# A change to a kernel

A Trainium2 kernel in raw Bass. Each change is traced through the code before it is run; then its result is given, and at the end why.

## The inputs

From the reference program:

~~~python
D_MODEL = 1024
BATCH = 1
SEQ = 1024
DEPTH = 1
DEC_BATCH = 8
DEC_SEQ = 8
PAST_LEN = 2048
PAGE_SIZE = 128
MIX_WIDTH = D_MODEL
DA_WIDTH = MIX_WIDTH // 2
DA_HEAD_DIM = 64
DA_HEADS = DA_WIDTH // (2 * DA_HEAD_DIM)
HG_WIDTH = MIX_WIDTH - DA_WIDTH
HG_EXPAND = 128
HG_HEADS = HG_WIDTH // HG_EXPAND
HG_DV = HG_WIDTH // HG_HEADS
HG_CHUNK = 64
Q_BLOCK = 128
N_GROUPS = 4
EXPERTS_PER_GROUP = 4
N_EXPERTS = N_GROUPS * EXPERTS_PER_GROUP
TOP_K_INNER = 2
EXPERT_FF = D_MODEL // 4
IN_COLS = 3 * DA_WIDTH + 4 * HG_WIDTH
EPS = 1e-6
NEG_INF = -1e30
kernel_name = "hymba_diffattn_hgrn2_hiermoe_step"
~~~

The reference program's inputs, by name, type and shape:

~~~text
x_prompt: float32 [1, 1024, 1024]
x_sample: float32 [8, 8, 1024]
cache_k: float32 [1, 160, 128, 4, 128]
cache_v: float32 [1, 160, 128, 4, 128]
state_hgrn: float32 [1, 8, 4, 128, 128]
page_table: int32 [8, 16]
norm1_w: float32 [1, 1024]
w_in: float32 [1, 1024, 3584]
q_norm_w: float32 [1, 64]
k_norm_w: float32 [1, 64]
lambda_q1: float32 [1, 64]
lambda_k1: float32 [1, 64]
lambda_q2: float32 [1, 64]
lambda_k2: float32 [1, 64]
subln_w: float32 [1, 128]
hg_lb: float32 [2, 512]
hg_norm_w: float32 [1, 128]
w_out: float32 [1, 1024, 1024]
norm2_w: float32 [1, 1024]
w_router_grp: float32 [1, 1024, 4]
b_router_grp: float32 [1, 4]
w_router_exp: float32 [1, 1024, 16]
b_router_exp: float32 [1, 16]
w_gate: float32 [1, 16, 1024, 256]
w_up: float32 [1, 16, 1024, 256]
w_down: float32 [1, 16, 256, 1024]
~~~

## The kernel

This version passes the check below. Parts that the changes do not touch are left out, as marked.

~~~python
from contextlib import ExitStack
import concourse.bass as bass
from concourse import mybir
F32 = mybir.dt.float32
F32R = mybir.dt.float32r
I32 = mybir.dt.int32
U8 = mybir.dt.uint8
ALU = mybir.AluOpType
ACT = mybir.ActivationFunctionType
AX = mybir.AxisListType
D = 1024
KD = D // 128
SEQ = 1024
NT = SEQ // 128
DB, DS = 8, 8
NS = DB * DS
TOK = SEQ + NS
TILES = NT + 1
GROUPS = [(0, 384), (384, 384), (768, 320)]
HEADS = 4
# ... lines 21 to 29 left out
LEVELS = 7
# ... lines 31 to 38 left out
class Steps:
    def __init__(self, eng, sem):
        self.eng, self.sem, self.n, self.turn, self.per = eng, sem, 0, 0, 0
# ... lines 42 to 44 left out
    def wait(self):
        self.eng.wait_ge(self.sem, self.turn * self.per + self.n)
    def begin(self, turn, per):
        self.turn, self.per, self.start = turn, per, self.n
    def end(self, turns):
        assert self.n - self.start == self.per, (self.n - self.start, self.per)
        self.n = self.start + turns * self.per
        self.turn, self.per = 0, 0
# ... lines 53 to 56 left out
def build(nc, a, out):
    with ExitStack() as ctx:
        m = Named()
        sb = lambda n, s, dt=F32: ctx.enter_context(nc.sbuf_tensor(n, s, dt))
        m.ident = sb("ident", [128, 128])
        m.ones = sb("ones", [128, 128])
        m.halves = sb("halves", [128, 128])
        m.causal = sb("causal", [128, 128])
        m.eps = sb("eps", [128, 1])
# ... lines 66 to 74 left out
        m.mixT = sb("mixT", [128, KD, TOK])
        m.qbd = sb("qbd", [128, HEADS, DB, 32])
        m.kS = sb("kS", [128, HEADS, NS])
        m.hn_rows = nc.dram_tensor("hn_rows", (TOK, D), F32, kind="Internal").ap()
        m.slot_rows = nc.dram_tensor("slot_rows", (SLOTS * 128, 1), F32, kind="Internal").ap()
        m.expert_rows = nc.dram_tensor("expert_rows", (SLOTS * 128, D), F32, kind="Internal").ap()
        m.zT = nc.dram_tensor("zT", (3, HEADS, 128, TOK), F32, kind="Internal").ap()
        m.zi = nc.dram_tensor("zi", (HEADS, TOK, 128), F32, kind="Internal").ap()
        m.ps = ctx.enter_context(nc.psum_tensor("ps", [128, 8, 512], F32))
        m.z_stored, m.v_stored = (ctx.enter_context(nc.semaphore(n)) for n in ("z_stored", "v_stored"))
        with ExitStack() as early:
            m.xh = early.enter_context(nc.sbuf_tensor("xh", [128, KD, TOK], F32R))
            m.xl = early.enter_context(nc.sbuf_tensor("xl", [128, KD, TOK], F32R))
# ... lines 88 to 92 left out
        with ExitStack() as late:
            m.xT = late.enter_context(nc.sbuf_tensor("xT", [128, KD, TOK], F32))
# ... lines 95 to 107 left out
    sb = lambda n, s, dt=F32: ctx.enter_context(nc.sbuf_tensor(n, s, dt))
    made = []
    def sem(n):
        made.append(ctx.enter_context(nc.semaphore(n)))
        return made[-1]
    sem.made = made
# ... lines 114 to 119 left out
def norm_phase(nc, a, m):
    with ExitStack() as ctx:
        sb, sem = scope(nc, ctx)
# ... lines 123 to 160 left out
        def _(pool):
            step = Steps(pool, pool_step)
            for t, v in ((m.ident, 0.0), (m.ones, 1.0 / 128), (m.halves, 0.0), (m.causal, 0.0), (m.eps, EPS)):
# ... lines 164 to 172 left out
            step(pool.memset(m.halves[0:64, 0:64], 1.0 / 64))
            step.wait()
            step(pool.memset(m.halves[64:128, 64:128], 1.0 / 64))
            step.wait()
            pool.sem_inc(split, 2)
            def rest(t, u, n):
                pool.wait_ge(rounded, t + 1)
                tok = bass.ds(t * 128, n)
                pool.tensor_tensor(m.xl[:, :, tok], xt[:, u, :, 0:n], m.xh[:, :, tok], ALU.subtract).then_inc(split, 1)
            with pool.Fori(0, NT // 2) as j:
# ... lines 183 to 188 left out
        def _(sp):
            def load(t, u, free):
                if free is not None:
                    sp.wait_ge(xs_ready, free)
                n = 128 if not isinstance(t, int) or t < NT else NS
# ... lines 194 to 197 left out
            with nc.allow_non_contiguous_dma("small weight vectors"):
                for dst, src in SMALL:
                    sp.dma_start(dst, src).then_inc(w_in, 16)
            with sp.Fori(1, NT // 2) as j:
# ... lines 202 to 205 left out
        def _(act):
            step = Steps(act, act_step)
            def scale_tile(t, u, n, turn):
                act.wait_ge(x_in[u], turn * 16 + 16)
                step(act.activation(junk[0:n, :], xb[0:n, u, :], ACT.Square, accum_out=ss[0:n, u:u + 1]))
                step.wait()
                step(act.activation(rs[0:n, u:u + 1], ss[0:n, u:u + 1], ACT.Ln, scale=1.0 / D, bias=m.eps[0:n, :]))
                step.wait()
                step(act.activation(rs[0:n, u:u + 1], rs[0:n, u:u + 1], ACT.Exp, scale=-0.5))
                step.wait()
                if not isinstance(t, int) or t >= 2:
# ... lines 217 to 222 left out
            with act.Fori(1, NT // 2) as j:
                step.begin(j - 1, 6)
                for u in range(2):
                    scale_tile(j * 2 + u, u, 128, j)
                step.end(NT // 2 - 1)
            scale_tile(NT, 0, NS, NT // 2)
            act.wait_ge(small, 1)
            act.activation(dots[:, :], dots[:, :], ACT.Exp).then_inc(small_exp, 1)
            act.activation(hb[:, :, :], hb[:, :, :], ACT.Exp).then_inc(small_exp, 1)
        @block.tensor
        def _(pe):
            pe.wait_ge(pool_step, POOL_ALL)
            def transpose_tile(t, u, n):
                pe.wait_ge(xs_ready, t + 1)
                for b in range(2):
                    if not isinstance(t, int) or t >= 2:
# ... lines 239 to 246 left out
            with pe.Fori(1, NT // 2) as j:
# ... lines 248 to 251 left out
        def _(dve):
# ... lines 253 to 261 left out
            step(dve.tensor_reduce(dots[:, :], prod[:, :, :], AX.X, ALU.add))
# ... lines 263 to 266 left out
            def evacuate(t, u, n):
# ... lines 268 to 274 left out
                dve.tensor_copy(m.xh[:, :, bass.ds(t * 128, n)], xt[:, u, :, 0:n]).then_inc(rounded, 1)
            with dve.Fori(0, NT // 2) as j:
# ... lines 277 to 290 left out
def proj_phase(nc, a, out, m):
# ... lines 292 to 295 left out
    with ExitStack() as ctx:
        sb, sem = scope(nc, ctx)
# ... lines 298 to 314 left out
        def _(sp):
            with sp.Fori(0, HEADS) as t:
                for n in range(NC):
                    sp.wait_ge(w_ready, t * NC + n + 1)
                    sp.sem_inc(sp_gate, 1)
                    sp.dma_start(w[:, n, :, :], w_in_d[:, :, bass.ds(t * 128 + FIRST[n], 128)]).then_inc(w_in[n], 16)
                    if n == 1:
                        sp.wait_ge(wv_ready, t + 1)
                        sp.sem_inc(sp_gate, 1)
                        for j, c in enumerate(FIRST_V):
                            sp.dma_start(wv[:, :, j * 128:j * 128 + 128], w_in_d[:, :, bass.ds(t * 128 + c, 128)]).then_inc(wv_in, 16)
        @block.gpsimd
        def _(pool):
# ... lines 328 to 333 left out
            with pool.Fori(0, HEADS) as t:
# ... lines 335 to 339 left out
                pool.dma_start(m.zi[t, SEQ:TOK, :], vs[0:NS, NT, 128:256]).then_inc(v_stored, 16)
# ... lines 341 to 343 left out
        def _(pe):
            def project(t, n):
# ... lines 346 to 348 left out
                for k in range(KD):
                    for i, (left, right) in enumerate(((wh, m.xh), (wh, m.xl), (wl, m.xh))):
                        for g, (c0, w0) in enumerate(GROUPS):
                            ins = pe.matmul(m.ps[:, 3 * u + g, 0:w0], left[:, u, k, :], right[:, k, c0:c0 + w0],
                                            start=(k == 0 and i == 0), stop=(k == KD - 1 and i == 2))
                ins.then_inc(z_done, 1)
            def project_v(t, j):
                pe.wait_ge(v_read, t * TILES + j + (2 if j == 0 else 1))
                for k in range(KD):
                    for i, (left, right) in enumerate(((m.xh, wvh), (m.xh, wvl), (m.xl, wvh))):
                        ins = pe.matmul(m.ps[0:rows(j), 6 + j % 2, 0:256], left[:, k, cols(j)], right[:, k, :],
# ... lines 360 to 363 left out
            with pe.Fori(0, HEADS) as t:
# ... lines 365 to 370 left out
        def _(act):
# ... lines 372 to 375 left out
            def read(t, n):
                act.wait_ge(z_done, t * NC + n + 3)
                for g, (c0, w0) in enumerate(GROUPS):
                    dst = m.mixT[:, bass.ds(t + HEADS * n, 1), c0:c0 + w0].squeeze(1)
                    ins = act.activation(dst, m.ps[:, 3 * n + g, 0:w0], ACT.Copy)
                ins.then_inc(z_read, 1)
            act.sem_inc(z_read, 2)
            with act.Fori(0, HEADS) as t:
# ... lines 384 to 391 left out
        def _(dve):
# ... lines 393 to 398 left out
            with dve.Fori(0, HEADS) as t:
# ... lines 400 to 407 left out
def attention_phase(nc, a, out, m):
# ... lines 409 to 411 left out
    with ExitStack() as ctx:
        sb, sem = scope(nc, ctx)
        sq, sk, rq, rk, qT, kT = (sb(f"a_{n}", [128, TOK]) for n in ("sq", "sk", "rq", "rk", "qT", "kT"))
# ... lines 415 to 419 left out
        oT = sb("a_oT", [128, SEQ])
        so = sb("a_so", [128, SEQ])
        ro = sb("a_ro", [128, SEQ])
# ... lines 423 to 427 left out
        zs = sb("a_zs", [128, TOK])
# ... lines 429 to 438 left out
        q_ready, k_ready = sem("a_q_ready"), sem("a_k_ready")
# ... lines 440 to 442 left out
        scored, max_ready, exp_done = sem("a_scored"), sem("a_max_ready"), sem("a_exp_done")
        a_ready, at_done, at_ready, av_done = sem("a_a_ready"), sem("a_at_done"), sem("a_at_ready"), sem("a_av_done")
        o_squared, o_meaned, o_read, ro_ready = (sem(n) for n in ("a_o_squared", "a_o_meaned", "a_o_read", "a_ro_ready"))
        head_done = sem("a_head_done")
# ... lines 447 to 451 left out
        def _(sp):
# ... lines 453 to 456 left out
            with sp.Fori(0, HEADS) as h:
                def load_w(n):
                    sp.wait_ge(w_ready, h * NZ + n + 1)
                    sp.sem_inc(sp_gate, 1)
                    sp.dma_start(w[:, :, :], w_in_d[:, :, bass.ds(h * 128 + FIRST[n], 128)]).then_inc(w_in, 16)
                load_w(0)
                sp.wait_ge(o_squared, h + 1)
# ... lines 464 to 472 left out
        def _(pool):
# ... lines 474 to 477 left out
            with pool.Fori(0, HEADS) as h:
                pool.wait_ge(q_ready, h + 1)
                for mm in range(2):
                    o = m.qbd[64 * mm:64 * mm + 64, h, :, 8 * mm:8 * mm + 8]
                    i = qT[64 * mm:64 * mm + 64, SEQ:TOK].rearrange("p (b t) -> p b t", b=DB)
# ... lines 483 to 485 left out
                pool.tensor_copy(m.kS[:, h, :], kT[:, SEQ:TOK]).then_inc(saved, 1)
# ... lines 487 to 494 left out
        def _(pe):
            def mean(n, s, banks):
                for (c0, w0), b in zip(GROUPS, banks):
                    last = pe.matmul(m.ps[:, b, 0:w0], m.halves[:, :], s[:, c0:c0 + w0], start=True, stop=True)
                last.then_inc(meaned[n], 1)
            pe.sem_inc(at_done, 1)
            with pe.Fori(0, HEADS) as h:
                pe.wait_ge(o_read, h + 1)
# ... lines 503 to 511 left out
                def project(q):
# ... lines 513 to 516 left out
                    for k in range(KD):
                        for j, (left, right) in enumerate(((wh, m.xh), (wh, m.xl), (wl, m.xh))):
                            ins = pe.matmul(m.ps[:, 7, 0:w0], left[:, n % 2, k, :], right[:, k, c0:c0 + w0],
                                            start=(k == 0 and j == 0), stop=(k == KD - 1 and j == 2))
                    ins.then_inc(z_done, 1)
                def score(i):
                    L = (i + 1) * 128
                    for mm in range(2):
                        if i:
                            pe.wait_ge(exp_done, h * 16 + 2 * i - 1 + mm)
# ... lines 527 to 554 left out
                pe.wait_ge(o_squared, h + 1 + 1)
                for g in range(2):
                    last = pe.matmul(m.ps[:, g, :], m.ones[:, :], so[:, g * 512:g * 512 + 512], start=True, stop=True)
                last.then_inc(o_meaned, 1)
        @block.scalar
        def _(act):
            step = Steps(act, act_step)
            act.sem_inc(o_read, 1)
            act.sem_inc(o_squared, 1)
            act.sem_inc(z_read, 1)
            load_ln_exp(nc, act)
            with act.Fori(0, HEADS) as h:
                step.begin(h, 2)
                for n, s in enumerate((sq, sk)):
                    z = m.mixT[:, bass.ds(h + HEADS * n, 1), :].squeeze(1)
                    act.activation(s[:, :], z, ACT.Square).then_inc(squared[n], 1)
                for n, (rr, banks) in enumerate(((rq, (0, 1, 2)), (rk, (3, 4, 5)))):
                    act.wait_ge(meaned[n], h + 1)
                    for (c0, w0), b in zip(GROUPS, banks):
                        last = act.activation(rr[:, c0:c0 + w0], m.ps[:, b, 0:w0], ACT.Ln, bias=m.eps[:, :])
                    last.then_inc(ms_read[n], 1)
                    act.wait_ge(ms_read[n], h + 1)
                    act.activation(rr[:, :], rr[:, :], ACT.Exp, scale=-0.5).then_inc(r_ready[n], 1)
# ... lines 578 to 586 left out
                def read_o(g):
                    act.wait_ge(av_done, h * NT + 4 * g + 4)
                    step(act.activation(oT[:, g * 512:g * 512 + 512], m.ps[:, 6, :], ACT.Copy))
                    return act.activation(so[:, g * 512:g * 512 + 512], m.ps[:, 6, :], ACT.Square)
                round_w(0)
                def exps(i):
                    L = (i + 1) * 128
                    for mm in range(2):
                        act.wait_ge(max_ready, h * 16 + 2 * i + mm + 1)
                        act.activation(P[:, mm, 0:L], flat[:, 1024 * mm:1024 * mm + L], ACT.Exp,
                                       bias=nmx[:, mm:mm + 1], accum_out=l[:, mm:mm + 1]).then_inc(exp_done, 1)
                exps(0)
                for i in range(NT):
# ... lines 600 to 609 left out
                    if i == 3:
                        act.wait_ge(head_done, h + 1)
                        read_o(0).then_inc(half_read, 1)
                read_o(1).then_inc(o_squared, 1)
                read_unit(UNITS - 1)
                act.wait_ge(o_meaned, h + 1)
                for g in range(2):
                    last = act.activation(ro[:, g * 512:g * 512 + 512], m.ps[:, g, :], ACT.Ln, bias=m.eps[:, :])
                last.then_inc(o_read, 1)
                act.wait_ge(o_read, h + 1 + 1)
                act.activation(ro[:, :], ro[:, :], ACT.Exp, scale=-0.5).then_inc(ro_ready, 1)
                step.end(HEADS)
        @block.vector
        def _(dve):
            step = Steps(dve, dve_step)
            dve.sem_inc(head_done, 1)
            dve.sem_inc(w_ready, 1)
            with dve.Fori(0, HEADS) as h:
                step.begin(h, 42)
                dve.wait_ge(r_ready[0], h + 1)
                dve.wait_ge(saved, h * 3 + 1)
                zq, zk = (m.mixT[:, bass.ds(h + HEADS * n, 1), :].squeeze(1) for n in range(2))
                dve.scalar_tensor_tensor(qT[:, :], zq, m.qw[:, :], rq[:, :], ALU.mult, ALU.mult).then_inc(q_ready, 1)
# ... lines 633 to 639 left out
                def maxes(i):
                    L = (i + 1) * 128
                    for mm in range(2):
# ... lines 643 to 646 left out
                        dve.tensor_reduce(nmx[:, mm:mm + 1], flat[:, 1024 * mm:1024 * mm + L], AX.X, ALU.max,
# ... lines 648 to 653 left out
                for i in range(NT):
                    L = (i + 1) * 128
                    dve.wait_ge(exp_done, h * 16 + 2 * i + 2)
# ... lines 657 to 668 left out
                        rest_of_w(1 + i // 2)
                dve.wait_ge(ro_ready, h + 1)
                dve.scalar_tensor_tensor(m.mixT[:, h, 0:SEQ], oT[:, :], m.subw[:, :], ro[:, :],
# ... lines 672 to 677 stand in the diff
    PLACE = {"q": 0, "f": 1, "g": 2}
    with ExitStack() as ctx:
        sb, sem = scope(nc, ctx)
        z = {n: sb(f"h_z{n}", [128, TOK]) for n in ORDER}
        si = sb("h_si", [128, 128], I32)
        ti = sb("h_ti", [128, 128], I32)
        xi = sb("h_xi", [128, 128], I32)
        sh = sb("h_sh", [128, 128], I32)
        gt = sb("h_gt", [128, 128], I32)
# ... lines 687 to 696 stand in the diff
        eB = sb("h_eB", [128, NT + DB])
        S = sb("h_S", [128, NT + 1, 128])
        Ss = sb("h_Ss", [128, DB, 128])
        Sn = sb("h_Sn", [128, DB, 128])
        vblk = sb("h_vblk", [NS, DB, 128])
        z_in = {n: sem(f"h_z_in_{n}") for n in ORDER}
        v_in = sem("h_v_in")
        vblk_ready = sem("h_vblk_ready")
        sig = {n: sem(f"h_sigmoid_{n}") for n in ("f", "q", "g")}
        s_in, stored = sem("h_s_in"), sem("h_stored")
        f_ready, lf_ready, b_ready, q_ready, g_ready = (sem(f"h_{n}_ready") for n in ("f", "lf", "b", "q", "g"))
        sub_done, exp_done, x_ready, level_done, level_read = (sem(f"h_{n}") for n in (
            "sub_done", "exp_done", "x_ready", "level_done", "level_read"))
        kd_sub, kd_exp, eb_ready, ke_ready, qe_ready = (sem(f"h_{n}") for n in (
            "kd_sub", "kd_exp", "eb_ready", "ke_ready", "qe_ready"))
        ket_done, ket_ready, u_done, us_done, s_ready = (sem(f"h_{n}") for n in (
            "ket_done", "ket_ready", "u_done", "us_done", "s_ready"))
        at_zero, o_done, o_squared, o_meaned, o_read, ro_ready, head_done = (sem(f"h_{n}") for n in (
# ... lines 715 to 725 stand in the diff
            x = t[:, 0:wd].rearrange("p (n two c) -> p n two c", two=2, c=c)
            n = wd // (2 * c)
            return x[:, :, 0, :], x[:, :, 1, :], x[:, :, 0, c - 1:c].to_broadcast([128, n, c])
        @block.sync
        def _(sp):
            state = a.state_hgrn[0, :, :, :, :].rearrange("b h k v -> h k b v")
# ... lines 732 to 751 stand in the diff
            for s in old_sems:
                pool.sem_clear(s)
            pool.iota(si[:, :], [[0, 128]], base=0, channel_multiplier=1).then_inc(iota_done, 1)
            pool.iota(ti[:, :], [[1, 128]], base=0, channel_multiplier=0).then_inc(iota_done, 1)
            pool.memset(S[:, 0, :], 0.0).then_inc(iota_done, 1)
            pool.memset(keep[:, :], 1.0).then_inc(iota_done, 1)
# ... lines 758 to 783 stand in the diff
            with pe.Fori(0, HEADS) as h:
                pe.wait_ge(o_read, h + 1)
                pe.wait_ge(ke_ready, h + 1)
                for t in range(TILES):
                    last = pe.transpose(flat[0:rows(t), (3072 + t * 128 if t < NT else 2560):(3200 + t * 128 if t < NT else 2688)],
                                        kd[:, cols(t)], m.ident[:, :])
# ... lines 790 to 793 left out
                    last = pe.matmul(flat[:, 3072 + t * 128:3200 + t * 128], ket[:, t, :], v[:, t, :], start=True, stop=True)
                last.then_inc(u_done, 1)
                for lv in range(NL):
# ... lines 797 to 803 stand in the diff
                    if lv >= 2:
                        pe.wait_ge(level_read, h * NL + lv - 1)
                    for t in range(NT):
                        last = pe.matmul(flat[:, 1024 * u + t * 128:1024 * u + t * 128 + 128],
                                         left[:, cols(t)], right[:, cols(t)], start=True, stop=True)
                    if lv in SL:
                        last = pe.matmul(m.ps[0:NS, 4 + u, 0:NS], left[:, cols(NT)], right[:, cols(NT)], start=True, stop=True)
                    last.then_inc(level_done, 1)
                pe.wait_ge(level_read, h * NL + NL)
                pe.wait_ge(vblk_ready, h + 1)
                for n in range(2):
                    last = pe.matmul(m.ps[:, 4 + n, :], ket[0:NS, NT, :],
                                     vblk[:, 4 * n:4 * n + 4, :].rearrange("p b e -> p (b e)"), start=True, stop=True)
# ... lines 817 to 822 stand in the diff
                    pe.matmul(o, v[:, t, :], AT[:, t, :], start=False, stop=True)
                for n in range(DB):
                    pe.matmul(m.ps[:, 2, n * DS:n * DS + DS], Ss[:, n, :], qe[:, SEQ + n * DS:SEQ + n * DS + DS],
# ... lines 826 to 829 left out
                pe.wait_ge(o_squared, h + 1)
                for o, s0, n0 in ((3 * 512, 0, 512), (6 * 512, 512, 512), (7 * 512, 1024, NS)):
                    last = pe.matmul(flat[:, o:o + n0], m.ones[:, :], so[:, s0:s0 + n0], start=True, stop=True)
                last.then_inc(o_meaned, 1)
        @block.scalar
        def _(act):
# ... lines 836 to 851 stand in the diff
                act.activation(eB[:, 0:NT].unsqueeze(2), bp, ACT.Exp)
                act.activation(eB[:, NT:NT + DB].unsqueeze(2), bs, ACT.Exp)
# ... lines 854 to 875 stand in the diff
            dve.wait_ge(iota_done, 6)
            setup(dve.tensor_tensor(xi[:, :], si[:, :], ti[:, :], ALU.bitwise_xor))
            setup(dve.tensor_tensor(gt[:, :], ti[:, :], si[:, :], ALU.is_gt))
            setup(dve.tensor_tensor(mask[:, LEVELS, :], ti[:, :], si[:, :], ALU.is_equal))
# ... lines 880 to 884 left out
            for lv in range(LEVELS):
                setup(dve.tensor_scalar(sh[:, :], xi[:, :], lv, None, ALU.logical_shift_right))
                setup.wait()
                setup(dve.scalar_tensor_tensor(mask[:, lv, :], sh[:, :], 1, gt[:, :], ALU.is_equal, ALU.mult))
# ... lines 889 to 904 stand in the diff
                for c0, c1, c in ((0, SEQ, 128), (SEQ, TOK, DS)):
                    bv = b[:, c0:c1].rearrange("p (n c) -> p n c", c=c)
# ... lines 907 to 917 stand in the diff
                    dve.wait_ge(level_done, h * NL + lv + 1)
                    if lv:
                        dve.wait_ge(level_read, h * NL + lv)
# ... lines 921 to 924 left out
                        last = dve.copy_predicated(AT[:, 4 * g2:4 * g2 + 4, :], mk,
                                                   m.ps[:, 2 * u + g2, :].rearrange("p (t n) -> p t n", t=4))
# ... lines 927 to 948 stand in the diff
                for t in range(NT):
                    ins = dve.scalar_tensor_tensor(S[:, t + 1, :], S[:, t, :], eB[:, t:t + 1],
                                                   flat[:, 3072 + t * 128:3200 + t * 128], ALU.mult, ALU.add)
                    step(ins)
                    step.wait()
# ... lines 954 to 961 stand in the diff
                    step(dve.scalar_tensor_tensor(Sn[:, n, :], Ss[:, n, :], eB[:, NT + n:NT + n + 1],
# ... lines 963 to 974 stand in the diff
        sb, sem = scope(nc, ctx)
        pt = sb("d_pt", [1, DB * PAGES], I32)
# ... lines 977 to 1001 left out
        so = sb("d_so", [128, HEADS, NS])
        ro = sb("d_ro", [128, HEADS, NS])
# ... lines 1004 to 1009 left out
        qb_ready, scored, max_ready, exp_done, c_ready = (sem(f"d_{n}") for n in (
            "qb_ready", "scored", "max_ready", "exp_done", "c_ready"))
        pt_done, pt_ready, new_done, new_read = (sem(f"d_{n}") for n in ("pt_done", "pt_ready", "new_done", "new_read"))
        av_done, acc_ready, picked, o_ready = (sem(f"d_{n}") for n in ("av_done", "acc_ready", "picked", "o_ready"))
        o_squared, o_meaned, o_read, ro_ready = (sem(f"d_{n}") for n in ("o_squared", "o_meaned", "o_read", "ro_ready"))
# ... lines 1015 to 1022 left out
        def requests(eng, unit):
            unit(0, 0, None)
            with eng.Fori(0, DB // 2 - 1) as i:
# ... lines 1026 to 1029 left out
        def _(sp):
            sp.dma_start(pt[:, :], a.page_table.rearrange("(o b) n -> o (b n)", o=1)).then_inc(pt_in, 16)
            sp.wait_ge(pt_in, 16)
            def page_numbers(b, g):
                _, pages = nc.values_load_multi_w_load_instructions(
                    pt[0:1, bass.ds(b * PAGES + g * PG, PG)], engines=[mybir.EngineType.SP], min_val=0,
# ... lines 1036 to 1062 left out
            with sp.Fori(1, DB // 2) as i:
# ... lines 1064 to 1077 left out
        def _(pe):
# ... lines 1079 to 1093 left out
            def transpose_map(b, u, g):
                if g:
                    pe.wait_ge(pt_ready, b * NPG + g)
                else:
                    pe.wait_ge(exp_done, b + 1)
# ... lines 1099 to 1118 left out
            def unit(b, u, i):
                last = isinstance(b, int) and b == DB - 1
                pe.wait_ge(qb_ready, b + 1)
                if i is not None:
                    pe.wait_ge(exp_done, b)
# ... lines 1124 to 1159 left out
            pe.wait_ge(exp_done, DB)
# ... lines 1161 to 1166 left out
            pe.wait_ge(o_squared, 1)
            pe.matmul(m.ps[:, 0, 0:HEADS * NS], m.ones[:, :], so[:, :, :].rearrange("p h t -> p (h t)"),
                      start=True, stop=True).then_inc(o_meaned, 1)
        @block.scalar
        def _(act):
# ... lines 1172 to 1179 left out
            def unit(b, u, i):
# ... lines 1181 to 1185 left out
                act.activation(P[:, u, 0:KEYS], flat[:, 0:KEYS], ACT.Exp, bias=nmx[:, :], accum_out=l[:, 0:1])
                act.activation(P[:, u, KEYS:KEYS + DS], sN[:, :], ACT.Exp, bias=nmx[:, :],
                               accum_out=l[:, 1:2]).then_inc(exp_done, 1)
                if not (isinstance(b, int) and b == DB - 1):
# ... lines 1190 to 1195 left out
            act.activation(so[:, :, :], oS[:, :, :], ACT.Square).then_inc(o_squared, 1)
            act.wait_ge(o_meaned, 1)
            mean = m.ps[:, 0, 0:HEADS * NS].rearrange("p (h t) -> p h t", h=HEADS)
            act.activation(ro[:, :, :], mean, ACT.Ln, bias=m.eps[:, :]).then_inc(o_read, 1)
            act.wait_ge(o_read, 1)
            act.activation(ro[:, :, :], ro[:, :, :], ACT.Exp, scale=-0.5).then_inc(ro_ready, 1)
        @block.vector
        def _(dve):
# ... lines 1204 to 1218 left out
            def queries(b, u):
                dve.tensor_copy(kb[:, u, :, :], m.kS[:, :, bass.ds(b * DS, DS)])
                dve.tensor_copy(qb[:, u, :, :], m.qbd[:, :, bass.ds(b, 1), :].squeeze(2)).then_inc(qb_ready, 1)
# ... lines 1222 to 1230 left out
            def unit(b, u, i):
                last = isinstance(b, int) and b == DB - 1
# ... lines 1233 to 1245 left out
                step(dve.tensor_reduce(mx[:, 0:1], flat[:, 0:KEYS], AX.X, ALU.max))
                step(dve.tensor_reduce(mx[:, 1:2], sN[:, :], AX.X, ALU.max))
                step.wait()
                dve.tensor_reduce(nmx[:, :], mx[:, :], AX.X, ALU.max, negate=True).then_inc(max_ready, 1)
# ... lines 1250 to 1254 left out
                dve.wait_ge(exp_done, b + 1)
# ... lines 1256 to 1263 left out
            def place(b):
                dve.wait_ge(picked, b + 1)
                dve.tensor_copy(oS[:, :, bass.ds(b * DS, DS)], OT.rearrange("p (h t) -> p h t", h=HEADS)).then_inc(o_ready, 1)
# ... lines 1267 to 1269 left out
            with dve.Fori(0, DB // 2 - 1) as i:
                step.begin(i, 10)
                unit(i * 2 + 1, 1, i)
                unit(i * 2 + 2, 0, i)
                step.end(DB // 2 - 1)
# ... lines 1275 to 1281 left out
            dve.scalar_tensor_tensor(m.mixT[:, 0:HEADS, SEQ:TOK], oS[:, :, :], m.subw[:, :], ro[:, :, :],
                                     ALU.mult, ALU.mult)
def mix_phase(nc, a, m):
    NR = NG + NE
    with ExitStack() as ctx:
        sb, sem = scope(nc, ctx)
# ... lines 1288 to 1300 left out
        before = sb("m_before", [128, 128])
# ... lines 1302 to 1316 left out
        mixed, h_ready, squared, hs_ready, transposed, evacuated, routed, logits = (sem(f"m_{n}") for n in (
            "mixed", "h_ready", "squared", "hs_ready", "transposed", "evacuated", "routed", "logits"))
        act_step, dve_step, pool_step = sem("m_act_step"), sem("m_dve_step"), sem("m_pool_step")
        shifted, exp_done, v_diff, exp2_done = (sem(f"m_{n}") for n in ("shifted", "exp_done", "v_diff", "exp2_done"))
# ... lines 1321 to 1356 left out
        def _(pool):
# ... lines 1358 to 1377 left out
            for p in (m.pos1, m.pos2):
                for t in range(TILES):
                    n = rows(t)
                    pool.indirect_dma_start(m.slot_rows, bass.IndirectOffsetOnAxis(ap=p[0:n, t:t + 1], axis=0),
# ... lines 1382 to 1385 left out
        def _(pe):
            def project(t):
                u, n = t % 2, rows(t)
                for b in range(2):
# ... lines 1390 to 1393 left out
                    for k in range(KD):
                        ins = pe.matmul(m.ps[0:n, 2 * u + b, :], m.mixT[:, k, cols(t)], wo[:, k, b * 512:b * 512 + 512],
                                        start=(k == 0), stop=(k == KD - 1))
                    ins.then_inc(mixed, 1)
# ... lines 1398 to 1433 left out
        def _(act):
            load_ln_exp(nc, act)
            step = Steps(act, act_step)
            for t in range(TILES):
# ... lines 1438 to 1442 left out
                step(act.activation(hs[0:n, u, :], m.Y[0:n, t, :], ACT.Square, accum_out=ss[0:n, u:u + 1]))
                step.wait()
                step(act.activation(ss[0:n, u:u + 1], ss[0:n, u:u + 1], ACT.Ln, scale=1.0 / D, bias=m.eps[0:n, :]))
                step.wait()
                step(act.activation(ss[0:n, u:u + 1], ss[0:n, u:u + 1], ACT.Exp, scale=-0.5))
# ... lines 1448 to 1450 left out
            act.activation(t4[:, :, :], t4[:, :, :], ACT.Exp).then_inc(exp_done, 1)
            act.wait_ge(v_diff, 1)
            act.activation(w2[:, :], w2[:, :], ACT.Exp).then_inc(exp2_done, 1)
        @block.vector
        def _(dve):
            step = Steps(dve, dve_step)
            def add_x(t):
                u, n = t % 2, rows(t)
                dve.wait_ge(x_in[u], (t // 2 + 1) * 16)
                for b in range(2):
                    dve.wait_ge(mixed, 2 * t + b + 1)
# ... lines 1462 to 1483 left out
            def first_max(oh, x, mx):
                do(dve.tensor_reduce(mx[:, :], x, AX.X, ALU.max))
                do(dve.tensor_tensor(oh[:, :, :], x, wide(mx), ALU.is_equal))
                do(dve.tensor_tensor(oh[:, :, :], oh[:, :, :], place[:, :, :], ALU.mult))
                do(dve.tensor_reduce(tm[:, :], oh[:, :, :], AX.X, ALU.max))
# ... lines 1489 to 1493 left out
            dve.wait_ge(exp_done, 1)
            do(dve.tensor_reduce(gz[:, :], t4[:, :, :], AX.X, ALU.add))
# ... lines 1496 to 1498 left out
            do(dve.tensor_reduce(es[:, :, :], t16[:, :, :, :].rearrange("p t g e -> p t e g"), AX.X, ALU.add))
# ... lines 1500 to 1529 left out
            for n, (s, p) in enumerate(((sel1, m.pos1), (sel2, m.pos2))):
                do(dve.tensor_tensor(s[:, :, :], s[:, :, :], pos[:, :, :], ALU.mult))
                do(dve.tensor_reduce(posf[:, n, :], s[:, :, :], AX.X, ALU.add))
# ... lines 1533 to 1537 left out
            do(dve.tensor_reduce(ef[:, :], over[:, :, :], AX.X, ALU.add))
# ... lines 1539 to 1545 left out
def moe_phase(nc, a, out, m):
    FC = FF // 128
    EW = KD * 2 * FF
    with ExitStack() as ctx:
        sb, sem = scope(nc, ctx)
# ... lines 1551 to 1562 left out
        back = m.mixT[:, :, :].rearrange("p k t -> p (k t)")[:, 0:8 * D].rearrange("p (s j d) -> p s j d", s=4, j=TOP)
# ... lines 1564 to 1579 left out
        def _(sp):
# ... lines 1581 to 1587 left out
            def replace(e, r, turn):
                tiles = sp.value_load(m.cum[0:1, bass.ds(e - RING, 1)], min_val=0, max_val=SLOTS)
# ... lines 1590 to 1602 left out
        def _(pool):
            def gather(i, u, turn):
# ... lines 1605 to 1607 left out
                pool.tensor_copy(idx[:, u:u + 1], m.slot_tok[:, bass.ds(i, 1)]).then_inc(idx_ready, 1)
                pool.wait_ge(idx_ready, i + 1)
                pool.sem_inc(pool_gate, 1)
                pool.indirect_dma_start(xg[:, u, :], None, m.hn_rows,
                                        bass.IndirectOffsetOnAxis(ap=idx[:, u:u + 1], axis=0)).then_inc(x_in[u], 16)
# ... lines 1613 to 1619 left out
            for t in range(TILES):
# ... lines 1621 to 1623 left out
                for j, p in enumerate((m.pos1, m.pos2)):
                    pool.indirect_dma_start(back[0:n, s, j, :], None, m.expert_rows,
                                            bass.IndirectOffsetOnAxis(ap=p[0:n, t:t + 1], axis=0)).then_inc(back_in[s], 16)
# ... lines 1627 to 1704 left out
        def _(act):
# ... lines 1706 to 1732 left out
            for t in range(TILES):
                act.wait_ge(added, t + 1)
                dst = out.y_prompt[0, t * 128:t * 128 + 128, :] if t < NT else out.y_sample.rearrange("b t d -> (b t) d")
                act.dma_start(dst, m.Y[0:rows(t), t, :]).then_inc(y_stored, 16)
            act.wait_ge(y_stored, 16 * TILES)
        @block.vector
        def _(dve):
# ... lines 1740 to 1750 left out
            def right(i, u, turn_):
# ... lines 1752 to 1809 left out
~~~

## The check

Each version is built for the chip and then run in the instruction-level simulator with its race detector on. The run must end, and the outputs must be finite and agree with the reference within bounds. A version can fail by a data race, a semaphore race, a deadlock, NaN or inf, wrong values, a read of memory that it has not written, or a refusal by the build. The simulator fills memory that was never written with NaN and refuses most reads of bytes that still belong to an earlier tile.

## Change 1, to the kernel above

~~~diff
--- before.py
+++ after.py
@@ -672,6 +672,7 @@
                                          ALU.mult, ALU.mult).then_inc(head_done, 1)
                 step.end(HEADS)
 def hgrn_phase(nc, a, out, m):
+    RL = 4
     NL = LEVELS + 1
     SL = list(range(SAMPLE_LEVELS)) + [LEVELS]
     ORDER = ("f", "q", "g")
@@ -687,10 +688,10 @@
         mask = sb("h_mask", [128, NL, 128], U8)
         bmask = sb("h_bmask", [NS, DB])
         keep = sb("h_keep", [128, TOK])
-        q, g, f, kk, lf, b, eb, qe, kd, oT, so, ro = (sb(f"h_{n}", [128, TOK]) for n in (
-            "q", "g", "f", "kk", "lf", "b", "eb", "qe", "kd", "oT", "so", "ro"))
-        E = sb("h_E", [128, 2, TOK])
-        X = sb("h_X", [128, 2, TOK])
+        q, f, kk, lf, b, eb, qe, kd, oT, so, ro = (sb(f"h_{n}", [128, TOK]) for n in (
+            "q", "f", "kk", "lf", "b", "eb", "qe", "kd", "oT", "so", "ro"))
+        E = sb("h_E", [128, RL, TOK])
+        X = sb("h_X", [128, RL, TOK])
         AT = sb("h_AT", [128, TILES, 128])
         v = sb("h_v", [128, TILES, 128])
         ket = sb("h_ket", [128, TILES, 128])
@@ -715,11 +716,21 @@
             "at_zero", "o_done", "o_squared", "o_meaned", "o_read", "ro_ready", "head_done"))
         sp_gate = sem("h_sp_gate")
         gate, gate_pool = sem("h_gate"), sem("h_gate_pool")
-        mixed = sem("h_mixed")
         iota_done, setup_step, dve_step = sem("h_iota_done"), sem("h_setup_step"), sem("h_dve_step")
         old_sems, m.old_sems = m.old_sems, sem.made
         block = ctx.enter_context(nc.Block())
         flat = m.ps[:, :, :].rearrange("p b n -> p (b n)")
+        def heads(eng, prepare, head, steps=None, per=0):
+            prepare(0)
+            with eng.Fori(0, HEADS - 1) as h:
+                if steps:
+                    steps.begin(h, per)
+                head(h, lambda: prepare(h + 1))
+                if steps:
+                    steps.end(HEADS - 1)
+            head(HEADS - 1, lambda: None)
+        def gate_of(h):
+            return m.mixT[:, bass.ds(h + HEADS, 1), :].squeeze(1)
         def halves(t, lv):
             c = 1 << lv
             wd = TOK if lv < SAMPLE_LEVELS else SEQ
@@ -732,20 +743,22 @@
             new = out.hgrn_sample[0, :, :, :, :].rearrange("b h k v -> h k b v")
             zi = m.zi[:, 0:SEQ, :].rearrange("h (t p) e -> h p t e", p=128)
             sp.sem_inc(stored, 1)
-            with sp.Fori(0, HEADS) as h:
+            def load_z(h):
                 for n, used in (("f", sig["f"]), ("q", q_ready), ("g", g_ready)):
                     sp.wait_ge(used, h + 1)
                     sp.sem_inc(sp_gate, 1)
                     sp.dma_start(z[n][:, :], m.zT[PLACE[n], h, :, :]).then_inc(z_in[n], 16)
+            def head(h, load_next_z):
                 sp.wait_ge(o_done, h + 1)
                 sp.sem_inc(sp_gate, 1)
                 sp.dma_start(v[:, 0:NT, :], zi[h, :, :, :]).then_inc(v_in, 16)
                 sp.dma_start(v[0:NS, NT, :], m.zi[h, SEQ:TOK, :]).then_inc(v_in, 16)
-                sp.wait_ge(head_done, h + 1)
                 sp.dma_start(Ss[:, :, :], state[h, :, :, :]).then_inc(s_in, 16)
+                load_next_z()
                 sp.wait_ge(s_ready, h * 2 + 2)
                 sp.dma_start(out.hgrn_prompt[0, 0, h, :, :], S[:, NT, :]).then_inc(stored, 16)
                 sp.dma_start(new[h, :, :, :], Sn[:, :, :]).then_inc(stored, 16)
+            heads(sp, load_z, head)
             sp.wait_ge(stored, 32 * HEADS + 1)
         @block.gpsimd
         def _(pool):
@@ -758,26 +771,29 @@
             pool.wait_ge(iota_done, 4)
             pool.memset(keep[:, 0:SEQ].rearrange("p (n c) -> p n c", c=128)[:, :, 0:1], 0.0).then_inc(iota_done, 1)
             pool.memset(keep[:, SEQ:TOK].rearrange("p (n c) -> p n c", c=DS)[:, :, 0:1], 0.0).then_inc(iota_done, 1)
-            with pool.Fori(0, HEADS) as h:
+            def head(h, _):
+                pool.wait_ge(kd_exp, h + 1)
+                pool.tensor_tensor(kd[:, :], kd[:, :], kk[:, :], ALU.mult).then_inc(ke_ready, 1)
                 pool.wait_ge(o_done, h + 1)
                 pool.sem_inc(gate_pool, 1)
                 pool.memset(AT[:, :, :], 0.0).then_inc(at_zero, 1)
-                pool.wait_ge(kd_exp, h + 1)
-                pool.tensor_tensor(kd[:, :], kd[:, :], kk[:, :], ALU.mult).then_inc(ke_ready, 1)
                 pool.wait_ge(q_ready, h + 1 + 1)
-                pool.wait_ge(eb_ready, h + 1)
-                pool.tensor_tensor(qe[:, :], eb[:, :], q[:, :], ALU.mult).then_inc(qe_ready, 1)
                 for lv in range(LEVELS):
-                    u = lv % 2
+                    u = lv % RL
                     pool.wait_ge(exp_done, h * LEVELS + lv + 1)
-                    if lv >= 2:
-                        pool.wait_ge(level_done, h * NL + lv - 1)
+                    if lv >= RL:
+                        pool.wait_ge(level_done, h * NL + lv - RL + 1)
                     ke, _, _ = halves(kk, lv)
                     _, qo, _ = halves(q, lv)
                     ee, eo, _ = halves(E[:, u, :], lv)
                     xe, xo, _ = halves(X[:, u, :], lv)
                     pool.tensor_tensor(xe, ee, ke, ALU.mult)
                     pool.tensor_tensor(xo, eo, qo, ALU.mult).then_inc(x_ready, 1)
+                    if lv == RL:
+                        pool.wait_ge(eb_ready, h + 1)
+                        pool.tensor_tensor(qe[:, :], eb[:, :], q[:, :], ALU.mult).then_inc(qe_ready, 1)
+            with pool.Fori(0, HEADS) as h:
+                head(h, None)
         @block.tensor
         def _(pe):
             pe.sem_inc(o_done, 1)
@@ -797,7 +813,7 @@
                     u = lv % 2
                     if lv < LEVELS:
                         pe.wait_ge(x_ready, h * LEVELS + lv + 1)
-                        left = right = X[:, u, :]
+                        left = right = X[:, lv % RL, :]
                     else:
                         left, right = kk, q
                         pe.wait_ge(q_ready, h + 1 + 1)
@@ -817,6 +833,7 @@
                 last.then_inc(us_done, 1)
                 pe.wait_ge(s_ready, h * 2 + 1)
                 pe.wait_ge(s_in, h * 16 + 16)
+                pe.wait_ge(qe_ready, h + 1)
                 for t in range(NT):
                     o = flat[:, t * 128:t * 128 + 128]
                     pe.matmul(o, S[:, t, :], qe[:, cols(t)], start=True, stop=False)
@@ -836,16 +853,17 @@
             OG = ((0, 0, 512), (1, 512, 512), (2, 1024, NS))
             act.sem_inc(o_read, 1)
             act.sem_inc(sig["f"], 1)
-            with act.Fori(0, HEADS) as h:
-                for n in ORDER:
+            def open_gates(h):
+                if not (isinstance(h, int) and h == 0):
+                    act.wait_ge(level_done, h * NL)
+                    act.wait_ge(qe_ready, h)
+                for n, dst in (("f", f[:, :]), ("q", q[:, :]), ("g", gate_of(h))):
                     act.wait_ge(z_in[n], h * 16 + 16)
-                    if n == "g":
-                        act.wait_ge(mixed, h + 1)
-                    dst = {"f": f, "q": q, "g": g}[n]
-                    act.activation(dst[:, :], z[n][:, :], ACT.Sigmoid).then_inc(sig[n], 1)
+                    act.activation(dst, z[n][:, :], ACT.Sigmoid).then_inc(sig[n], 1)
                 load_ln_exp(nc, act)
                 act.wait_ge(f_ready, h + 1)
                 act.activation(lf[:, :], f[:, :], ACT.Ln).then_inc(lf_ready, 1)
+            def decays(h):
                 act.wait_ge(b_ready, h + 1)
                 bp = b[:, 0:SEQ].rearrange("p (n c) -> p n c", c=128)[:, :, 127:128]
                 bs = b[:, SEQ:TOK].rearrange("p (n c) -> p n c", c=DS)[:, :, DS - 1:DS]
@@ -854,22 +872,32 @@
                 act.activation(eb[:, :], b[:, :], ACT.Exp).then_inc(eb_ready, 1)
                 act.wait_ge(kd_sub, h + 1)
                 act.activation(kd[:, :], kd[:, :], ACT.Exp).then_inc(kd_exp, 1)
+            def head(h, last):
                 for lv in range(LEVELS):
                     wd = TOK if lv < SAMPLE_LEVELS else SEQ
                     act.wait_ge(sub_done, h * LEVELS + lv + 1)
-                    act.activation(E[:, lv % 2, 0:wd], E[:, lv % 2, 0:wd], ACT.Exp).then_inc(exp_done, 1)
+                    act.activation(E[:, lv % RL, 0:wd], E[:, lv % RL, 0:wd], ACT.Exp).then_inc(exp_done, 1)
+                if not last:
+                    open_gates(h + 1)
                 act.wait_ge(o_done, h + 1 + 1)
                 act.wait_ge(head_done, h + 1)
                 for bk, s0, n0 in OG:
                     act.activation(oT[:, s0:s0 + n0], m.ps[:, bk, 0:n0], ACT.Copy)
-                    last = act.activation(so[:, s0:s0 + n0], m.ps[:, bk, 0:n0], ACT.Square)
-                last.then_inc(o_squared, 1)
+                    ins = act.activation(so[:, s0:s0 + n0], m.ps[:, bk, 0:n0], ACT.Square)
+                ins.then_inc(o_squared, 1)
+                if not last:
+                    decays(h + 1)
                 act.wait_ge(o_meaned, h + 1)
                 for bk, (_, s0, n0) in zip((3, 6, 7), OG):
-                    last = act.activation(ro[:, s0:s0 + n0], m.ps[:, bk, 0:n0], ACT.Ln, bias=m.eps[:, :])
-                last.then_inc(o_read, 1)
+                    ins = act.activation(ro[:, s0:s0 + n0], m.ps[:, bk, 0:n0], ACT.Ln, bias=m.eps[:, :])
+                ins.then_inc(o_read, 1)
                 act.wait_ge(o_read, h + 1 + 1)
                 act.activation(ro[:, :], ro[:, :], ACT.Exp, scale=-0.5).then_inc(ro_ready, 1)
+            open_gates(0)
+            decays(0)
+            with act.Fori(0, HEADS - 1) as h:
+                head(h, False)
+            head(HEADS - 1, True)
         @block.vector
         def _(dve):
             setup = Steps(dve, setup_step)
@@ -889,16 +917,16 @@
                 setup.wait()
             step = Steps(dve, dve_step)
             dve.sem_inc(head_done, 1)
-            dve.sem_inc(mixed, 1)
             dve.sem_inc(q_ready, 1)
             dve.sem_inc(g_ready, 1)
-            with dve.Fori(0, HEADS) as h:
-                step.begin(h, 18)
+            def prepare(h):
                 dve.wait_ge(sig["f"], h + 1 + 1)
                 step(dve.tensor_scalar(f[:, :], f[:, :], m.lb1[:, bass.ds(h, 1)], m.lb[:, bass.ds(h, 1)], ALU.mult, ALU.add))
                 step.wait()
                 dve.sem_inc(f_ready, 1)
                 step(dve.tensor_scalar(kk[:, :], f[:, :], -1.0, 1.0, ALU.mult, ALU.add))
+                dve.wait_ge(sig["q"], h + 1)
+                dve.tensor_tensor(q[:, :], q[:, :], z["q"][:, :], ALU.mult).then_inc(q_ready, 1)
                 dve.wait_ge(lf_ready, h + 1)
                 dve.tensor_tensor_scan(b[:, :], keep[:, :], lf[:, :], 0.0, ALU.mult, ALU.add).then_inc(b_ready, 1)
                 dve.wait_ge(b_ready, h + 1)
@@ -907,11 +935,14 @@
                     kv = kd[:, c0:c1].rearrange("p (n c) -> p n c", c=c)
                     last = dve.tensor_tensor(kv, bv[:, :, c - 1:c].to_broadcast([128, (c1 - c0) // c, c]), bv, ALU.subtract)
                 last.then_inc(kd_sub, 1)
+                dve.wait_ge(sig["g"], h + 1)
+                dve.tensor_tensor(gate_of(h), gate_of(h), z["g"][:, :], ALU.mult).then_inc(g_ready, 1)
+            def head(h, prepare_next):
                 def subs(lv):
-                    if lv >= 2:
-                        dve.wait_ge(x_ready, h * LEVELS + lv - 1)
+                    if lv >= RL:
+                        dve.wait_ge(x_ready, h * LEVELS + lv - RL + 1)
                     be, bo, br = halves(b, lv)
-                    ee, eo, _ = halves(E[:, lv % 2, :], lv)
+                    ee, eo, _ = halves(E[:, lv % RL, :], lv)
                     dve.tensor_tensor(ee, br, be, ALU.subtract)
                     dve.tensor_tensor(eo, bo, br, ALU.subtract).then_inc(sub_done, 1)
                 def collect(lv):
@@ -927,22 +958,18 @@
                     if lv in SL:
                         last = dve.copy_predicated(AT[0:NS, NT, 0:NS], mask[0:NS, lv, 0:NS], m.ps[0:NS, 4 + u, 0:NS])
                     last.then_inc(level_read, 1)
-                subs(0)
-                subs(1)
-                dve.wait_ge(sig["q"], h + 1)
-                dve.tensor_tensor(q[:, :], q[:, :], z["q"][:, :], ALU.mult).then_inc(q_ready, 1)
+                for lv in range(RL):
+                    subs(lv)
                 dve.wait_ge(v_in, h * 32 + 32)
                 dve.tensor_tensor(vblk[:, :, :], v[0:NS, NT, :].unsqueeze(1).to_broadcast([NS, DB, 128]),
                                   bmask[:, :].unsqueeze(2).to_broadcast([NS, DB, 128]), ALU.mult).then_inc(vblk_ready, 1)
-                dve.wait_ge(sig["g"], h + 1)
-                dve.tensor_tensor(g[:, :], g[:, :], z["g"][:, :], ALU.mult).then_inc(g_ready, 1)
                 dve.wait_ge(ket_done, h + 1)
                 for n in range(2):
                     dve.tensor_copy(ket[:, 4 * n:4 * n + 4, :], m.ps[:, 6 + n, :].rearrange("p (t e) -> p t e", t=4))
                 dve.tensor_copy(ket[0:NS, NT, :], m.ps[0:NS, 5, 0:128]).then_inc(ket_ready, 1)
                 dve.wait_ge(at_zero, h + 1)
                 collect(0)
-                subs(2)
+                subs(RL)
                 dve.wait_ge(eb_ready, h + 1)
                 dve.wait_ge(u_done, h + 1)
                 dve.wait_ge(stored, h * 32 + 1)
@@ -954,8 +981,8 @@
                 dve.sem_inc(s_ready, 1)
                 for lv in range(1, NL):
                     collect(lv)
-                    if lv + 2 < LEVELS:
-                        subs(lv + 2)
+                    if lv + RL < LEVELS:
+                        subs(lv + RL)
                 dve.wait_ge(us_done, h + 1)
                 dve.wait_ge(s_in, h * 16 + 16)
                 for n in range(DB):
@@ -963,12 +990,13 @@
                                                   flat[:, 2048 + n * 128:2176 + n * 128], ALU.mult, ALU.add))
                 step.wait()
                 dve.sem_inc(s_ready, 1)
+                prepare_next()
                 dve.wait_ge(ro_ready, h + 1)
                 dve.scalar_tensor_tensor(oT[:, :], oT[:, :], m.hgw[:, :], ro[:, :], ALU.mult, ALU.mult).then_inc(head_done, 1)
                 dve.wait_ge(head_done, h + 1 + 1)
                 dve.wait_ge(g_ready, h + 1 + 1)
-                dve.tensor_tensor(m.mixT[:, bass.ds(h + HEADS, 1), :].squeeze(1), oT[:, :], g[:, :], ALU.mult).then_inc(mixed, 1)
-                step.end(HEADS)
+                dve.tensor_tensor(gate_of(h), oT[:, :], gate_of(h), ALU.mult)
+            heads(dve, prepare, head, step, 18)
 def decode_phase(nc, a, out, m):
     KEYS = PAGES * PAGE
     with ExitStack() as ctx:
~~~

### Trace

1. Diff in order.
 - Adds `RL = 4`. Drops buffer `g`; `E` and `X` grow from 2 to 4 slots.
 - Drops semaphore `mixed`. Adds `heads` (prologue, a loop of 3, then a last head) and `gate_of(h)` (slot 4+h of `mixT`).
 - SP: `load_z` runs one head ahead; the `head_done` wait before the `Ss` load goes.
 - Pool: `ke` moves first; `qe` moves behind level 4; slots go modulo 4.
 - PE: `X[:, lv % RL, :]`, and a new wait on `qe_ready`.
 - Act: split into `open_gates`, `decays` and `head`.
 - DVE: split into `prepare` and `head`; the final multiply goes in place in `mixT` with no increment.

2. Space. One [128, TOK] row is 1088*4 = 4352 bytes. Growth is 4*4352 - 4352 = 13056 bytes per partition. The printed tiles of this phase add up to about 134 KB, and the printed permanent ones to about 42 KB. Lines 66 to 74 and 88 to 92 are left out, so no total can be formed, and nothing printed shows an overflow of the roughly 208 KiB that the Trainium skill (SBUF) gives as usable.

3. Step counts on DVE. `prepare(0)` makes 2 steps with turn 0, so n = 2 at `step.begin(h, 18)`. The body makes 8 (`S`) + 8 (`Sn`) + 2 (`f`, `kk` of the next head) = 18, so the assert holds. In trip h=1 the first `S` wait is 18+3 = 21: 2 + 18 + 1 steps have been issued. After `end(3)` n = 56, and the last head goes on from there. The counts agree.

4. Can `z` be overwritten early? `load_z(h+1)` waits for `sig["f"]`, `q_ready` and `g_ready` at h+2. Each starts at 1 and gains one per prepared head, so h+2 means that head h's sigmoid or product has read `z`. For head 0 the value 1 comes from the initial increments. Safe.

5. `Ss` without the `head_done` wait. Readers in head h-1 are PE (the `Ss[:, n, :]` matmuls) and DVE (`Sn`). SP waits `o_done >= h+1`, which follows the PE readers, and in its previous head it passed `s_ready >= 2(h-1)+2`, incremented after `Sn` and `step.wait()`. Both readers are closed.

6. Slots of `E`. `subs(4)` waits `x_ready >= 7h+1`, which is level 0 multiplied by Pool; `subs(6)` waits 7h+3, level 2. Correct for modulo 4. The first four of head h+1 carry no wait: their slots last held levels 4, 5, 6 and 3 of head h. DVE has collected all eight levels by then, so PE waited on those `x_ready` values and Pool is done with `E`.

7. Slots of `X`. Pool at level 4 waits `level_done >= 8h+1`, at level 6 waits 8h+3: the former occupant has been read. At a new head Pool waits `o_done >= h+1` before it writes `X`, after all of PE's level matmuls of the former head. Level 2 is the last written at full TOK width, and PE's sample columns use only levels 0 to 2 and level 7, so no unwritten column is read.

8. `q`, `f` and the gates rewritten by `open_gates(h+1)`. It waits `level_done >= 8(h+1)` and `qe_ready >= h+1`. PE has then read `q` and `kk` at level 7, Pool has finished `xo` and `qe`. `f` was read by DVE's `kk` step, which precedes DVE's `q_ready` increment that PE needed, and by Act's own `Ln`, which is closed through `lf_ready`, DVE's scan and Act's `b_ready` wait. Closed.

9. DVE `prepare(h+1)` rewrites `kk`, `b` and `kd`. It comes after `collect(7)`, so PE and Pool are finished with `kk`. `b` was read by Act for `eB` and `eb`; DVE passed `eb_ready >= h+1` in head h. `kd` was read by Pool and then by PE's transposes; DVE passed `ket_done >= h+1`. `lf` is rewritten only after `f_ready >= h+2`, behind the former scan in DVE's order. All ordered.

10. `decays(h+1)` writes `eB` and `eb`. It waits `b_ready >= h+2`, made after DVE's `S` and `Sn` reads of `eB`. Pool's `eb` read is covered by the `qe_ready` wait of step 8. `qe` is rewritten only after Pool's `o_done` wait, and PE now waits `qe_ready >= h+1` before reading it.

11. Does the lost `mixed` leave `oT` open? DVE's last multiply of head h reads `oT` after the `head_done` increment, and Act overwrites `oT` in head h+1 after `head_done >= h+2`, which alone does not cover that read. But Act first waits for `sub_done` at 7(h+1)+1 and beyond, incremented by DVE instructions issued behind the multiply. The Trainium skill (PSUM) states that VectorE's queue is strict FIFO, and its vector page that the next op does not start until the pipe empties unless it is not held. Seven later `sub_done` increments, collects and PE's `o_done` lie between, so the read is over.

12. `gate_of`. Slots 4 to 7 held attention's `zk`, read in the former phase; the old version also wrote them in this phase. Act writes slot 4+h, DVE multiplies in place after `sig["g"] >= h+1`, then waits `g_ready >= h+2` before the last product. Act's early write goes to slot 5+h while DVE uses 4+h, so they are disjoint.

13. PSUM. PE's head h+1 transposes write banks 5, 6 and 7. Act's `Ln` reads of 3, 6 and 7 close through `o_read`. DVE's `Sn` reads of banks 4 and 5 close through `ke_ready >= h+2`, which descends from `prepare(h+1)`, issued after `Sn`. PE's `o` writes go to banks 0 to 2 after all `level_read`, apart from `Sn`.

14. Is there a cycle? Act at `open_gates(h+1)` needs levels, `qe` and `z`. Levels need DVE collects, which need `u_done`, `eb_ready` (from `decays(h)`) and `stored` of the former head. `z` needs only products of `prepare(h)`. `f_ready` needs DVE past `Sn`, hence `us_done` and `s_in`, neither needing Act. Then Act reads `o`; PE's `o` needs `s_ready` at 2h+1 and `qe`. `decays(h+1)` needs `b_ready` and `kd_sub`, which DVE gives before it waits on `ro_ready`. Pool's `qe` at level 4 needs `eb_ready`, already given. No ring forms. For the last head `lambda: None` and `last` skip the extra loads evenly: `load_z`, `open_gates`, `decays` and `prepare` each run 4 times.

15. Weighing. No printed line shows a fault. The riskiest new access is Act's overwrite of `oT` after `mixed` was removed; `act.wait_ge(sub_done, h * LEVELS + lv + 1)` closes it. What remains is the unseen space total. The forecast is a pass.

Verdict before the run: it passes the check (chance of passing: 83 in 100).

### Result

The version passed the check.

## Why change 1 passed

A near version failed with a data race:

~~~text
RaceCondition: Single-core race (core 0)
WRITE(h_q) without proper synchronization with prior op READ(h_q) which is Pool instruction #92, but this WRITE is only synchronized with Pool instructions through #91.
Prior Instruction I-2485 :  PL TensorTensor wait:S[h_eb_ready]>=R[Pool_tmp_2426] out=[dt.float32@h_qe_set:[[1088, 128], [1, 1088]]] in=[dt.float32@h_eb_set:[[1088, 128], [1, 1088]], dt.float32@h_q_set:[[1088, 128], [1, 1088]]] op=AluOpType.mult  update:S[h_qe_ready]++1
[cut]
~~~

From that version to this one:

~~~diff
--- before.py
+++ after.py
@@ -790,6 +790,7 @@
                     pool.tensor_tensor(xe, ee, ke, ALU.mult)
                     pool.tensor_tensor(xo, eo, qo, ALU.mult).then_inc(x_ready, 1)
-                pool.wait_ge(eb_ready, h + 1)
-                pool.tensor_tensor(qe[:, :], eb[:, :], q[:, :], ALU.mult).then_inc(qe_ready, 1)
+                    if lv == RL:
+                        pool.wait_ge(eb_ready, h + 1)
+                        pool.tensor_tensor(qe[:, :], eb[:, :], q[:, :], ALU.mult).then_inc(qe_ready, 1)
             with pool.Fori(0, HEADS) as h:
                 head(h, None)
@@ -856,4 +857,5 @@
                 if not (isinstance(h, int) and h == 0):
                     act.wait_ge(level_done, h * NL)
+                    act.wait_ge(qe_ready, h)
                 for n, dst in (("f", f[:, :]), ("q", q[:, :]), ("g", gate_of(h))):
                     act.wait_ge(z_in[n], h * 16 + 16)
@@ -864,6 +866,4 @@
             def decays(h):
                 act.wait_ge(b_ready, h + 1)
-                if not (isinstance(h, int) and h == 0):
-                    act.wait_ge(qe_ready, h)
                 bp = b[:, 0:SEQ].rearrange("p (n c) -> p n c", c=128)[:, :, 127:128]
                 bs = b[:, SEQ:TOK].rearrange("p (n c) -> p n c", c=DS)[:, :, DS - 1:DS]
~~~

The place where the near version broke is `q`, which `open_gates(h + 1)` overwrites with the next head's sigmoid while Pool's `qe` multiply still needs the old one. Here Act passes `act.wait_ge(level_done, h * NL)` and `act.wait_ge(qe_ready, h)` before the first sigmoid, so for head h+1 the multiply of head h has raised `qe_ready` to h+1.

The near version put that multiply after the level loop and the `qe_ready` wait in `decays`, behind the sigmoids. Its `level_done` wait reaches furthest into Pool through PE's `x_ready` waits, whose last increment stood just before the multiply. The message says the same: the write is synchronized through Pool #91, the read of `h_q` is #92, and the printed prior instruction updates `h_qe_ready`. The writer is not named; it is likely Act's sigmoid into `q`.

In the passing version the multiply also stands under `if lv == RL:`, ahead of the `x_ready` increments of levels 5 and 6. Either edit alone may have sufficed; not run. The deciding rule is from the message and code: a wait covers Pool only up to the instruction whose increment it follows. The removed wait in `decays` guarded `eb`, and `open_gates` precedes `decays` on Act, so that stays covered.

On a chip. No chip run of this version is shown, and a pass in the simulator leaves that open.

The trace in hindsight. The forecast was right. Step 8 decided it: it tied the rewrite of `q` to `qe_ready >= h+1`, the wait that the near version placed too late. Step 10 then carried that wait over to `eb`.

Step 14 is false in "neither needing Act": `us_done` follows `level_read`, whose levels need Act's `exp_done`. Those exponentials are issued before `open_gates`, so there is still no ring. Its "`z` needs only products of `prepare(h)`" is also too narrow: `load_z(h + 1)` waits for Act's `sig["f"]` too and stands behind SP's `o_done` wait, but both are raised before Act reaches `open_gates(h + 1)`. Step 15 named `oT` as the riskiest access, but the near run broke at `q`.

Step 2 left the space total open because of omitted lines; the pass settles that it fits. Step 7's levels 0 to 2 rest on `SAMPLE_LEVELS`, whose value is not printed.

To carry over. When a producer is moved one loop trip ahead, list every reader of the buffer it overwrites, and check that the wait before the write follows the last read, not just an earlier instruction of that reader's engine.
